# A change to a kernel

A Trainium2 kernel in Tile. Each change is traced through the code before it is run; then its result is given, and at the end why.

## The inputs

From the reference program:

~~~python
D_MODEL = 1024
BATCH = 1
SEQ = 512
DEPTH = 2
GRID_W = 64
CTX_LEN = 256
N_MIXERS = 4
GROUP_WIDTH = D_MODEL // N_MIXERS
HEAD_DIM = 64
A_HEADS = GROUP_WIDTH // HEAD_DIM
A_KV_HEADS = A_HEADS // 2
WINDOW = 128
BLK = 128
B_HEADS = GROUP_WIDTH // HEAD_DIM
B_QK_DIM = HEAD_DIM // 2
C_HEADS = GROUP_WIDTH // HEAD_DIM
RET_CHUNK = 128
D_HEADS = GROUP_WIDTH // HEAD_DIM
NA_ROWS = 8
NA_COLS = 16
NA_QCB = 16
NA_KCB = 2 * NA_QCB
D_FF = 4 * D_MODEL
ROPE_BASE = 10000.0
EPS = 1e-6
NEG_INF = -1e30
IN_WIDTHS = (A_HEADS * HEAD_DIM, A_KV_HEADS * HEAD_DIM, A_KV_HEADS * HEAD_DIM,
             2 * B_HEADS * B_QK_DIM, 2 * B_HEADS * B_QK_DIM, B_HEADS * HEAD_DIM,
             C_HEADS * HEAD_DIM, C_HEADS * HEAD_DIM, C_HEADS * HEAD_DIM, C_HEADS * HEAD_DIM,
             D_HEADS * HEAD_DIM, D_HEADS * HEAD_DIM, D_HEADS * HEAD_DIM)
IN_WIDTH = sum(IN_WIDTHS)
kernel_name = 'hybrid_parallel_heads_dit_block'
~~~

The reference program's inputs, by name, type and shape:

~~~text
x: float32 [1, 512, 1024]
c: float32 [1, 1024]
ctx: float32 [1, 256, 1024]
c_ctx: float32 [1024]
w_mod: float32 [2, 1024, 6144]
b_mod: float32 [2, 6144]
norm1_g: float32 [2, 1024]
norm2_g: float32 [2, 1024]
w_in: float32 [2, 1024, 3072]
w_out: float32 [2, 1024, 1024]
a_qnorm_g: float32 [2, 64]
a_knorm_g: float32 [2, 64]
a_sink: float32 [2, 4]
b_qnorm_g: float32 [2, 32]
b_knorm_g: float32 [2, 32]
b_lambda_q1: float32 [2, 32]
b_lambda_k1: float32 [2, 32]
b_lambda_q2: float32 [2, 32]
b_lambda_k2: float32 [2, 32]
b_subln_g: float32 [2, 64]
c_decay_fwd: float32 [2, 4]
c_decay_bwd: float32 [2, 4]
c_gn_g: float32 [2, 64]
d_qnorm_g: float32 [2, 64]
d_knorm_g: float32 [2, 64]
d_rpb: float32 [2, 4, 15, 31]
w_mlp1: float32 [2, 1024, 4096]
w_mlp2: float32 [2, 4096, 1024]
~~~

## The kernel

This version passes the check below.

~~~python
import math
from contextlib import ExitStack
import numpy as np
import concourse.bass as bass
import concourse.tile as tile
from concourse import mybir
from concourse._compat import with_exitstack
F32 = mybir.dt.float32
F32R = mybir.dt.float32r
AF = mybir.ActivationFunctionType
OP = mybir.AluOpType
PSUM = bass.MemoryType.PSUM
D = 1024
NX = 512
NC_ = 256
NT = NX + NC_
DEPTH = 2
DFF = 4096
EPS = 1e-6
NEG = -1e30
KC = 8
SRC_COLS = {'a_q': 0, 'a_k': 256, 'a_v': 384, 'b_q': 512, 'b_k': 768, 'b_v': 1024,
            'c_q': 1280, 'c_k': 1536, 'c_v': 1792, 'c_g': 2048, 'd_q': 2304, 'd_k': 2560, 'd_v': 2816}
def in_tiles():
    t = []
    def add(name, base, cols):
        t.append((name, [SRC_COLS[base] + c for c in cols]))
    r64 = list(range(64))
    for r in range(2):
        add(f'aq{r}', 'a_q', [r * 64 + c for c in r64] + [(2 + r) * 64 + c for c in r64])
    add('ak', 'a_k', range(128))
    add('av', 'a_v', range(128))
    for g, parts in (('b', 'qkv'), ('c', 'qkvg'), ('d', 'qkv')):
        for u in range(2):
            for p in parts:
                add(f'{g}{p}{u}', f'{g}_{p}', range(u * 128, u * 128 + 128))
    return t
TILES = in_tiles()
TIDX = {n: i for i, (n, _) in enumerate(TILES)}
COLS = ['n1'] * 8 + ['n2'] * 8 + ['bm'] * 48 + ['aq', 'aqp', 'ak', 'akp', 'bq', 'bqp', 'bk', 'bkp', 'bs', 'cg', 'dq', 'dk']
CB = {'n1': 0, 'n2': 8, 'bm': 16}
for _i, _n in enumerate(COLS[64:]):
    CB[_n] = 64 + _i
NCOL = len(COLS)
LEAD = 0.25
MMB = 3
PTB = 2
PSB = 2
ZQ = 4
U3 = 21
WB = 4
BOOST = 100
def weave(units, ins, ats, cost_in, cost_at, tail, lead, boost):
    n = len(units)
    ready = {}
    def fill_stream():
        for i, (x, u) in enumerate(units):
            g = ins[x](u)
            done = 0
            try:
                while True:
                    done += next(g)
                    yield i + min(done / cost_in[x], 0.99)
            except StopIteration as e:
                ready[i] = e.value
            yield i + 1.0
        if tail is not None:
            done = 0
            for c in tail:
                done += c
                yield n + done / 30e3
        while True:
            yield 1e9
    fs = fill_stream()
    pos = 0.0
    for i, (x, u) in enumerate(units):
        while i not in ready:
            pos = next(fs)
        done = 0
        g = ats[x](u, *ready[i])
        while True:
            with boost():
                c = next(g, None)
            if c is None:
                break
            done += c
            goal = i + 1 + min(done / cost_at[x], 1.0) + lead
            while pos < goal:
                pos = next(fs)
    if tail is not None:
        for _ in tail:
            pass
@with_exitstack
def body(ctx: ExitStack, tc, A):
    nc = tc.nc
    V, S, G, T, SY = nc.vector, nc.scalar, nc.gpsimd, nc.tensor, nc.sync
    cons = ctx.enter_context(tc.tile_pool(name="cons", bufs=1))
    main = ctx.enter_context(tc.tile_pool(name="main", bufs=1))
    wp = ctx.enter_context(tc.tile_pool(name="wp", bufs=2))
    pp = ctx.enter_context(tc.tile_pool(name="pp", bufs=1, space=PSUM))
    dr = ctx.enter_context(tc.tile_pool(name="dr", bufs=1, space=bass.MemoryType.DRAM))
    cnt = [0]
    def nm(p):
        cnt[0] += 1
        return f"{p}{cnt[0]}"
    def psmm():
        return pp.tile([128, 512], F32, name=nm("mm"), tag="mm", bufs=MMB)
    def pst():
        return pp.tile([128, 512], F32, name=nm("pt"), tag="pt", bufs=PTB)
    def pso():
        return pp.tile([128, 512], F32, name=nm("po"), tag="po", bufs=1)
    def pss():
        return pp.tile([128, 512], F32, name=nm("ps"), tag="ps", bufs=PSB)
    S.preload_act_table_set("natural_log_exp_and_others")
    ident = cons.tile([128, 128], F32, name="ident")
    SY.dma_start(out=ident, in_=A['ident'])
    gcols = {}
    for G, w in ((1, D), (2, 64), (4, 32)):
        t = cons.tile([128, G], F32, name=f"gcol{G}")
        V.memset(t, 0.0)
        for i in range(G):
            V.memset(t[128 // G * i:128 // G * (i + 1), i:i + 1], 1.0 / w)
        gcols[G] = t
    zcol = cons.tile([128, 1], F32, name="zcol")
    V.memset(zcol, 0.0)
    epsc = cons.tile([128, 1], F32, name="epsc")
    V.memset(epsc, EPS)
    colc = cons.tile([128, 2, NCOL], F32, name="colc")
    SY.dma_start(out=colc, in_=A['cols'])
    cc = cons.tile([128, 2, 8], F32, name="cc")
    SY.dma_start(out=cc, in_=A['cc'])
    rowb = cons.tile([128, 2, 12 + 128], F32, name="rowb")
    SY.dma_start(out=rowb, in_=A['rowb'])
    ce = cons.tile([128, 2, 8], F32, name="ce")
    S.activation(ce, cc, AF.Exp, scale=-1.0)
    V.tensor_scalar(ce, ce, 1.0, None, op0=OP.add)
    V.reciprocal(ce, ce)
    sil = cons.tile([128, 8, 2], F32, name="sil")
    V.tensor_tensor(sil.rearrange("p k v -> p v k"), ce, cc, op=OP.mult)
    sel2 = cons.tile([128, 2, 2], F32, name="sel2")
    V.memset(sel2, 0.0)
    for v in range(2):
        V.memset(sel2[:, v, v:v + 1], 1.0)
    def rstd(ps, sq, n, G):
        J = n // 128
        st = ps[0][0][:, 0:J * G]
        for j in range(J):
            T.matmul(st[:, G * j:G * j + G], lhsT=sq[:, 128 * j:128 * j + 128], rhs=gcols[G], start=True, stop=True)
        e3 = cons.tile([128, 32], F32, name=nm("e3"), tag="rs", bufs=4)[:, 0:J * G]
        e4 = cons.tile([128, 32], F32, name=nm("e4"), tag="rs", bufs=4)[:, 0:J * G]
        S.activation(e3, st, AF.Ln, bias=epsc)
        S.activation(e3, e3, AF.Exp, scale=-0.5)
        V.scalar_tensor_tensor(e4, st, EPS, e3, op0=OP.add, op1=OP.mult)
        V.tensor_tensor(e4, e4, e3, op=OP.mult)
        V.scalar_tensor_tensor(e4, e4, -3.0, e3, op0=OP.add, op1=OP.mult)
        S.activation(sq[:, 0:n].rearrange("p (c r) -> p c r", r=128 // G), e4.unsqueeze(2).to_broadcast([128, J * G, 128 // G]), AF.Copy)
        for ap, s, l in ps:
            for j in range(l // 128):
                T.transpose(ap[:, 128 * j:128 * j + 128], sq[:, s + 128 * j:s + 128 * j + 128], ident)
    def split(src, hi, lo):
        S.activation(hi, src, AF.Copy)
        V.tensor_tensor(lo, src, hi.bitcast(F32), op=OP.subtract)
    def wload(src):
        res = []
        for c in range(0, 1024, 512):
            r = wp.tile([128, 512], F32, name=nm("wr"), tag="wr", bufs=3)
            SY.dma_start(out=r, in_=src[:, c:c + 512])
            hi = wp.tile([128, 512], F32R, name=nm("wh"), tag="wh", bufs=WB)
            lo = wp.tile([128, 512], F32R, name=nm("wl"), tag="wl", bufs=WB)
            split(r, hi, lo)
            res.append((hi.rearrange("p (k m) -> p k m", m=128), lo.rearrange("p (k m) -> p k m", m=128)))
        return res
    xd = None
    def halves(n):
        r = [(0, 512)]
        if n > 512:
            r.append((512, n - 512))
        return r
    def drain(g):
        try:
            while True:
                next(g)
        except StopIteration as e:
            return e.value
    def gemm(w, act, n):
        outs = [(psmm()[:, :l], s, l) for s, l in halves(n)]
        for p, s, l in outs:
            for hf, (whi, wlo) in enumerate(w):
                for k in range(4):
                    ah, al = act[4 * hf + k]
                    T.matmul(p, lhsT=whi[:, k], rhs=ah[:, s:s + l], start=(hf + k == 0), stop=False)
                    T.matmul(p, lhsT=whi[:, k], rhs=al[:, s:s + l], start=False, stop=False)
                    T.matmul(p, lhsT=wlo[:, k], rhs=ah[:, s:s + l], start=False, stop=(4 * hf + k == 7))
                    if k % 2 == 1:
                        yield 6 * l * 0.43
        return outs
    def u3(p):
        return main.tile([128, 768], F32, name=nm(p), tag="u3", bufs=U3)
    def u3r(p):
        return main.tile([128, 768], F32R, name=nm(p), tag="u3", bufs=U3)
    def zq(pool):
        return pool.tile([128, 768], F32, name=nm("zq"), tag="zq", bufs=ZQ)
    def zm(pool):
        return pool.tile([128, 768], F32, name=nm("zm"), tag="zm", bufs=2)
    def mod_cols(L, modc, row, c0, n):
        p2 = pst()
        for j in range(n):
            T.transpose(p2[:, 2 * j:2 * j + 2], row[:, 128 * j:128 * j + 128], ident[0:2, 0:2])
        V.tensor_tensor(modc[:, c0:c0 + n, :], p2[:, 0:2 * n].rearrange("p (j v) -> p j v", v=2),
                        colc[:, L, 16 + c0:16 + c0 + n].unsqueeze(2).to_broadcast([128, n, 2]), op=OP.add)
    def mods_first(modc):
        for nb in range(8):
            p = psmm()
            for a, l in ((0, 768), (768, 768), (1536, 512)):
                r = main.tile([128, 768], F32, name=nm("w0"), tag="h", bufs=16)
                SY.dma_start(out=r[:, :l], in_=A['wmod0'][nb, :, a:a + l])
                for j in range(l // 256):
                    k = a // 256 + j
                    T.matmul(p[0:2, 0:256], lhsT=sil[:, k, :], rhs=r[:, 256 * j:256 * j + 256], start=(k == 0), stop=(k == 7))
            row = wp.tile([2, 512], F32, name=nm("mrow"), tag="wr", bufs=3)
            S.activation(row[:, 0:256], p[0:2, 0:256], AF.Copy)
            mod_cols(0, modc, row, 2 * nb, 2)
    def mods_pe(L, modc, blocks):
        for nb in blocks:
            p = psmm()
            for k in range(8):
                r = wp.tile([128, 512], F32, name=nm("wr"), tag="wr", bufs=3)
                SY.dma_start(out=r, in_=A['wmod'][L, nb, k // 2][:, 512 * (k % 2):512 * (k % 2) + 512])
                T.matmul(p[0:2, :], lhsT=sil[:, k, :], rhs=r, start=(k == 0), stop=(k == 7))
                yield 858
            row = wp.tile([2, 512], F32, name=nm("mrow"), tag="wr", bufs=3)
            S.activation(row, p[0:2, :], AF.Copy)
            mod_cols(L, modc, row, 4 * nb, 4)
            yield 500
    def mods_dve(L, modc, blocks, pool):
        for nb in blocks:
            acc = pool.tile([128, 2, 512], F32, name=nm("acc"), tag="acc", bufs=2)
            for kk in range(4):
                r = pool.tile([128, 1024], F32, name=nm("wm"), tag="wm", bufs=2)
                SY.dma_start(out=r, in_=A['wmod'][L, nb, kk])
                r2 = r.rearrange("p (k m) -> p k m", m=512)
                for j in range(2):
                    k = 2 * kk + j
                    for v in range(2):
                        if k == 0:
                            V.tensor_scalar(acc[:, v], r2[:, j], sil[:, k, v:v + 1], None, op0=OP.mult)
                        else:
                            V.scalar_tensor_tensor(acc[:, v], r2[:, j], sil[:, k, v:v + 1], acc[:, v], op0=OP.mult, op1=OP.add)
                if kk < 3:
                    yield 0
            p = pst()
            for v in range(2):
                T.matmul(p[0:2, :], lhsT=sel2[:, v, :], rhs=acc[:, v], start=(v == 0), stop=(v == 1))
            row = wp.tile([2, 512], F32, name=nm("mrow"), tag="wr", bufs=3)
            S.activation(row, p[0:2, :], AF.Copy)
            mod_cols(L, modc, row, 4 * nb, 4)
            yield 0
    def sqacc(pool, acc, xk, n, first):
        if first:
            S.activation(acc[:, :n], xk, AF.Square)
        else:
            sq = zq(pool)
            S.activation(sq[:, :n], xk, AF.Square)
            V.tensor_tensor(acc[:, :n], acc[:, :n], sq[:, :n], op=OP.add)
    def nacc():
        return main.tile([128, 768], F32, name=nm("nacc"), tag="nacc", bufs=1)
    def norm(pool, acc, xt, n, gcol, modc, base):
        ps = [(pss()[:, :l], s, l) for s, l in halves(n)]
        rstd(ps, acc, n, 1)
        y = zm(pool)
        for p, s, l in ps:
            S.activation(y[:, s:s + l], p, AF.Copy)
        gs = cons.tile([128, 8, 2], F32, name=nm("gs"), tag="gs", bufs=2)
        V.tensor_scalar(gs, modc[:, base + 8:base + 16, :], 1.0, -0.5, op0=OP.add, op1=OP.mult)
        V.tensor_tensor(gs, gs, gcol.unsqueeze(2).to_broadcast([128, 8, 2]), op=OP.mult)
        h = []
        for k in range(KC):
            u = zq(pool)
            V.tensor_tensor(u[:, :n], xt(k)[:, :n], y[:, :n], op=OP.mult)
            for v, (s, l) in enumerate(halves(n)):
                V.tensor_scalar(u[:, s:s + l], u[:, s:s + l], gs[:, k, v:v + 1], modc[:, base + k, v:v + 1],
                                op0=OP.mult, op1=OP.add)
            hh = main.tile([128, 768], F32R, name=nm("hh"), tag="h", bufs=16)
            hl = main.tile([128, 768], F32R, name=nm("hl"), tag="h", bufs=16)
            split(u[:, :n], hh[:, :n], hl[:, :n])
            h.append((hh, hl))
        return h
    prev_x = None
    modcs = [cons.tile([128, 48, 2], F32, name=f"modc{L}") for L in range(DEPTH)]
    for L in range(DEPTH):
        last = L == DEPTH - 1
        nq = NX if last else NT
        lam_init = 0.8 - 0.6 * math.exp(-0.3 * L)
        cl = colc[:, L, :]
        rb = rowb[:, L, :]
        modc = modcs[L]
        att = ExitStack()
        ap_ = att.enter_context(tc.tile_pool(name=f"att{L}", bufs=1))
        if prev_x is None:
            xts = []
            for c in range(8):
                t = u3("x")
                SY.dma_start(out=t, in_=A['xT'][:, c, :])
                xts.append(t)
            xsrc = A['xT']
            mods_first(modc)
        else:
            xts = prev_x
            xsrc = xd
        if prev_x is None:
            acc1 = nacc()
            for k in range(KC):
                sqacc(ap_, acc1, xts[k], NT, k == 0)
        h = norm(ap_, acc1, lambda k: xts[k], NT, cl[:, 0:8], modc, 0)
        def col(n):
            return cl[:, CB[n]:CB[n] + 1]
        gsc = cons.tile([128, 12], F32, name=nm("gsc"), tag="gsc", bufs=2)
        GI = {}
        for i, (n, f) in enumerate((('aq', -0.5 / 8), ('aqp', -0.5 / 8), ('ak', -0.5), ('akp', -0.5),
                                    ('bq', -0.5 * 32 ** -0.5), ('bqp', -0.5 * 32 ** -0.5), ('bk', -0.5), ('bkp', -0.5),
                                    ('bs', -0.5 * (1.0 - lam_init)), ('cg', -0.5), ('dq', -0.5 / 8), ('dk', -0.5))):
            V.tensor_scalar(gsc[:, i:i + 1], col(n), f, None, op0=OP.mult)
            GI[n] = gsc[:, i:i + 1]
        lt = cons.tile([128, 64], F32, name=nm("lt"), tag="lt", bufs=2)
        ls = cons.tile([128, 3], F32, name=nm("ls"), tag="ls", bufs=2)
        V.tensor_tensor(lt[:, 0:32], rb[:, 12:44], rb[:, 44:76], op=OP.mult)
        V.tensor_tensor(lt[:, 32:64], rb[:, 76:108], rb[:, 108:140], op=OP.mult)
        V.tensor_reduce(ls[:, 0:2], lt.rearrange("p (a b) -> p a b", b=32), axis=mybir.AxisListType.X, op=OP.add)
        S.activation(ls[:, 0:2], ls[:, 0:2], AF.Exp)
        V.tensor_scalar(ls[:, 2:3], ls[:, 0:1], ls[:, 1:2], lam_init, op0=OP.subtract, op1=OP.add)
        nlam = cons.tile([128, 1], F32, name=nm("nlam"), tag="nlam", bufs=2)
        V.tensor_scalar(nlam, ls[:, 2:3], -1.0, None, op0=OP.mult)
        lg = cons.tile([128, 8], F32, name=nm("lg"), tag="lg", bufs=2)
        lsg_emit(nc, cons, nm, rb[:, 4:12], lg)
        nlg = cons.tile([128, 8], F32, name=nm("nlg"), tag="nlg", bufs=2)
        V.tensor_scalar(nlg, lg, -1.0, None, op0=OP.mult)
        of = [None] * 8
        def oft(c):
            of[c] = u3("of")
            return of[c]
        def inproj(name, n):
            return (yield from gemm(wload(A['win'][L, TIDX[name]]), h, n))
        def perm(ap):
            return ap[:, 0:512].rearrange("p (b r c) -> p r b c", b=4, r=8, c=16)
        def nat(ap):
            return ap.rearrange("p (r b c) -> p r b c", b=4, r=8, c=16)
        def hltile(nn):
            return u3r(nn)
        def ropetab(kind, gc, gp):
            t = ap_.tile([128, 2, 512], F32, name=nm("rt"), tag="grp", bufs=3)
            SY.dma_start(out=t, in_=A['rope' + kind])
            V.tensor_scalar(t[:, 0], t[:, 0], gc, None, op0=OP.mult)
            V.tensor_scalar(t[:, 1], t[:, 1], gp, None, op0=OP.mult)
            return t
        def qk(name, n, G, tab=None, gc=None, mask=None, permute=False):
            ps = yield from inproj(name, n)
            sq, t = zq(ap_), zq(ap_)
            for p, s, l in ps:
                if permute and s == 0:
                    S.activation(perm(sq), nat(p), AF.Square)
                else:
                    S.activation(sq[:, s:s + l], p, AF.Square)
            for p, s, l in ps:
                if tab is not None and s == 0:
                    sh = zq(ap_)
                    V.stream_shuffle(sh[:, 0:512], p, mask)
                    V.tensor_tensor(t[:, 0:512], p, tab[:, 0], op=OP.mult)
                    V.tensor_tensor(sh[:, 0:512], sh[:, 0:512], tab[:, 1], op=OP.mult)
                    V.tensor_tensor(t[:, 0:512], t[:, 0:512], sh[:, 0:512], op=OP.add)
                elif permute and s == 0:
                    S.activation(perm(t), nat(p), AF.Copy, scale=gc)
                else:
                    S.activation(t[:, s:s + l], p, AF.Copy, scale=gc)
            yield 0
            rstd(ps, sq, n, G)
            yield n * 1.7
            for p, s, l in ps:
                V.tensor_tensor(t[:, s:s + l], t[:, s:s + l], p, op=OP.mult)
            hi, lo = hltile("qh"), hltile("ql")
            split(t[:, :n], hi[:, :n], lo[:, :n])
            yield 0
            return hi, lo
        def vt(name, permute=False):
            ps = yield from inproj(name, NT)
            raw = zq(ap_)
            for p, s, l in ps:
                if permute and s == 0:
                    S.activation(perm(raw), nat(p), AF.Copy)
                else:
                    S.activation(raw[:, s:s + l], p, AF.Copy)
            vv = ap_.tile([128, 2, 6, 128], F32R, name=nm("vv"), tag="v", bufs=2)
            for s, l in halves(NT):
                p = pst()
                j0, nj = s // 128, l // 128
                for j in range(nj):
                    T.transpose(p[:, 128 * j:128 * j + 128], raw[:, s + 128 * j:s + 128 * j + 128], ident)
                pv = p[:, :l].rearrange("p (j h c) -> p h j c", h=2, c=64)
                split(pv, vv[:, :, j0:j0 + nj, 0:64], vv[:, :, j0:j0 + nj, 64:128])
                yield l
            return vv
        def mm3(out, lh, ll, rh, rl, start, stop):
            T.matmul(out, lhsT=lh, rhs=rh, start=start, stop=False)
            T.matmul(out, lhsT=lh, rhs=rl, start=False, stop=False)
            T.matmul(out, lhsT=ll, rhs=rh, start=False, stop=stop)
        def pvmm(po, c0, l, vv, hh, t, ph, pl, start, stop):
            if stop:
                T.matmul(po[0:64, c0:c0 + l], lhsT=vv[:, hh, t, 0:64], rhs=pl, start=False, stop=False)
            T.matmul(po[:, c0:c0 + l], lhsT=vv[:, hh, t], rhs=ph, start=start, stop=stop)
            if not stop:
                T.matmul(po[0:64, c0:c0 + l], lhsT=vv[:, hh, t, 0:64], rhs=pl, start=False, stop=False)
        def evac_t(po, l):
            ev = ap_.tile([64, 512], F32, name=nm("ev"), tag="PT", bufs=4)
            S.activation(ev[:, :l], po[64:128, :l], AF.Copy)
            return ev
        def ptile():
            return ap_.tile([128, 768], F32, name=nm("P"), tag="P", bufs=4)
        def smalls():
            return cons.tile([128, 16], F32, name=nm("sm"), tag="sm", bufs=8)
        def ptt():
            return (ap_.tile([128, 512], F32R, name=nm("pth"), tag="PT", bufs=4),
                    ap_.tile([128, 512], F32R, name=nm("ptl"), tag="PT", bufs=4))
        def rowmax(dst, src, init, acc):
            V.tensor_tensor_reduce(dst, src, zcol.to_broadcast([128, src.shape[-1]]), 1.0, init, OP.add, OP.max, acc)
        def band_pair(items, sinks):
            sm = smalls()
            psc = pss()
            res = []
            for i, (n, q, k, mask) in enumerate(items):
                qs = slice(128 * n, 128 * n + 128)
                mm3(psc[:, 256 * i:256 * i + 256], q[0][:, qs], q[1][:, qs], k[0][:, 512:768], k[1][:, 512:768], True, True)
            yield 700
            for i, (n, q, k, mask) in enumerate(items):
                win = [] if n >= 4 else [t for t in (n - 1, n, n + 1) if 0 <= t < 4]
                w = 128 * len(win)
                P = ptile()
                rowmax(P[:, w:w + 256], psc[:, 256 * i:256 * i + 256], NEG if sinks is None else sinks[:, i:i + 1], sm[:, i:i + 1])
                if w:
                    qs = slice(128 * n, 128 * n + 128)
                    ks = slice(128 * win[0], 128 * win[0] + w)
                    ps = pss()
                    mm3(ps[:, :w], q[0][:, qs], q[1][:, qs], k[0][:, ks], k[1][:, ks], True, True)
                    V.tensor_tensor_reduce(P[:, :w], ps[:, :w], mask, 1.0, sm[:, i:i + 1], OP.add, OP.max, sm[:, 2 + i:3 + i])
                    yield 450
                res.append((P, win + [4, 5], w))
            ms = sm[:, 2:4] if res[0][2] else sm[:, 0:2]
            V.tensor_scalar(sm[:, 4:6], ms, -1.0, None, op0=OP.mult)
            for i, (P, _, w) in enumerate(res):
                S.activation(P[:, :w + 256], P[:, :w + 256], AF.Exp, bias=sm[:, 4 + i:5 + i], accum_out=sm[:, 6 + i:7 + i])
            if sinks is not None:
                V.tensor_tensor(sm[:, 10:12], sm[:, 4:6], sinks, op=OP.add)
                S.activation(sm[:, 10:12], sm[:, 10:12], AF.Exp)
                V.tensor_tensor(sm[:, 6:8], sm[:, 6:8], sm[:, 10:12], op=OP.add)
            V.reciprocal(sm[:, 12:14], sm[:, 6:8])
            for i, (P, _, w) in enumerate(res):
                S.activation(P[:, :w + 256], P[:, :w + 256], AF.Copy, scale=sm[:, 12 + i:13 + i])
            yield 0
            return [(P, kts) for P, kts, _ in res]
        nblk = 4 if last else 6
        m16 = [(i + 16) % 32 for i in range(32)]
        m8 = [i ^ 8 for i in range(32)]
        tabs = {}
        def grptile():
            return ap_.tile([128, 1024], F32, name=nm("gp"), tag="grp", bufs=3)
        def in_a(_):
            tabq, tabk = ropetab('A', GI['aq'], GI['aqp']), ropetab('A', GI['ak'], GI['akp'])
            k = yield from qk('ak', NT, 2, tabk, GI['ak'], m16)
            v = yield from vt('av')
            q = []
            for r in range(2):
                q.append((yield from qk(f'aq{r}', nq, 2, tabq, GI['aq'], m16)))
            return q, k, v
        def at_a(_, q, k, v):
            vv = v
            amask = grptile()
            SY.dma_start(out=amask[:, 0:384], in_=A['amask'])
            o = [oft(0), oft(1)]
            for n in range(nblk):
                po = pso()
                for g in range(2):
                    rows = slice(64 * g, 64 * g + 64)
                    kr = (k[0][rows], k[1][rows])
                    am = amask[:, {0: 128}.get(n, 0):{3: 256}.get(n, 384)]
                    Ps = yield from band_pair([(n, (q[r][0][rows], q[r][1][rows]), kr, am) for r in range(2)],
                                              rb[:, 2 * g:2 * g + 2])
                    kts = Ps[0][1]
                    for i in range(0, len(kts), 2):
                        kk = kts[i:i + 2]
                        pt = pst()
                        for a in range(len(kk)):
                            for r in range(2):
                                T.transpose(pt[:, 256 * a + 128 * r:256 * a + 128 * r + 128],
                                            Ps[r][0][:, 128 * (i + a):128 * (i + a) + 128], ident)
                        pth, ptl = ptt()
                        l = 256 * len(kk)
                        split(pt[:, :l], pth[:, :l], ptl[:, :l])
                        for a, t in enumerate(kk):
                            cs = slice(256 * a, 256 * a + 256)
                            pvmm(po, 256 * g, 256, vv, g, t, pth[:, cs], ptl[:, cs], i + a == 0, i + a == len(kts) - 1)
                        yield 540 * len(kk)
                ev = evac_t(po, 512)
                for g in range(2):
                    for r in range(2):
                        c = 256 * g + 128 * r
                        V.tensor_tensor(o[r][64 * g:64 * g + 64, 128 * n:128 * n + 128], po[0:64, c:c + 128],
                                        ev[:, c:c + 128], op=OP.add)
        def headnorm(raw, n):
            sq = zm(ap_)
            S.activation(sq[:, :n], raw[:, :n], AF.Square)
            ps = [(pss()[:, :l], s, l) for s, l in halves(n)]
            rstd(ps, sq, n, 2)
            return ps
        def in_b(u):
            if u == 0:
                tabs['b'] = ropetab('B', GI['bq'], GI['bqp']), ropetab('B', GI['bk'], GI['bkp'])
            tabq, tabk = tabs['b']
            k = yield from qk(f'bk{u}', NT, 4, tabk, GI['bk'], m8)
            v = yield from vt(f'bv{u}')
            q = yield from qk(f'bq{u}', nq, 4, tabq, GI['bq'], m8)
            return q, k, v
        def at_b(u, q, k, v):
            vv = v
            raw = oft(2 + u)
            for hh in range(2):
                st = []
                for j in range(2):
                    m = 32 * (2 * hh + j)
                    qs = u3r("qs")
                    ks = u3r("ks")
                    for i in range(4):
                        SY.dma_start(out=qs[32 * i:32 * i + 32, :nq].bitcast(F32), in_=q[i // 2][m:m + 32, :nq].bitcast(F32))
                        SY.dma_start(out=ks[32 * i:32 * i + 32, :].bitcast(F32), in_=k[i % 2][m:m + 32, :].bitcast(F32))
                    st.append((qs, ks))
                rows = slice(64 * hh, 64 * hh + 64)
                for n2 in range(nblk // 2):
                    Ps = []
                    lo_k = 0 if n2 < 2 else 512
                    nk = 768 - lo_k
                    for n in (2 * n2, 2 * n2 + 1):
                        sm = smalls()
                        qsl = slice(128 * n, 128 * n + 128)
                        psc = pss()
                        for j in range(2):
                            T.matmul(psc[:, 256 * j:256 * j + 256], lhsT=st[j][0][:, qsl], rhs=st[j][1][:, 512:768], start=True, stop=True)
                        Pj = []
                        for j in range(2):
                            P = ptile()
                            rowmax(P[:, 512 - lo_k:768 - lo_k], psc[:, 256 * j:256 * j + 256], NEG, sm[:, j:j + 1])
                            if lo_k == 0:
                                ps = pss()
                                T.matmul(ps, lhsT=st[j][0][:, qsl], rhs=st[j][1][:, 0:512], start=True, stop=True)
                                rowmax(P[:, 0:512], ps, sm[:, j:j + 1], sm[:, 2 + j:3 + j])
                            Pj.append(P)
                        V.tensor_scalar(sm[:, 6:8], sm[:, 2:4] if lo_k == 0 else sm[:, 0:2], -1.0, None, op0=OP.mult)
                        yield 330
                        for j in range(2):
                            S.activation(Pj[j][:, :nk], Pj[j][:, :nk], AF.Exp, bias=sm[:, 6 + j:7 + j], accum_out=sm[:, 4 + j:5 + j])
                        V.reciprocal(sm[:, 8:10], sm[:, 4:6])
                        V.tensor_scalar(sm[:, 10:11], sm[:, 9:10], nlam, None, op0=OP.mult)
                        S.activation(Pj[0][:, :nk], Pj[0][:, :nk], AF.Copy, scale=sm[:, 8:9])
                        V.scalar_tensor_tensor(Pj[0][:, :nk], Pj[1][:, :nk], sm[:, 10:11], Pj[0][:, :nk], op0=OP.mult, op1=OP.add)
                        Ps.append(Pj[0])
                        yield 330
                    po = pso()
                    kts = list(range(lo_k // 128, 6))
                    for i in range(0, len(kts), 2):
                        pt = pst()
                        for a in range(2):
                            for b in range(2):
                                T.transpose(pt[:, 256 * a + 128 * b:256 * a + 128 * b + 128],
                                            Ps[b][:, 128 * (i + a):128 * (i + a) + 128], ident)
                        pth, ptl = ptt()
                        split(pt, pth, ptl)
                        for a in range(2):
                            cs = slice(256 * a, 256 * a + 256)
                            t = kts[i + a]
                            pvmm(po, 0, 256, vv, hh, t, pth[:, cs], ptl[:, cs], i + a == 0, i + a == len(kts) - 1)
                        yield 1080
                    ev = evac_t(po, 256)
                    V.tensor_tensor(raw[rows, 256 * n2:256 * n2 + 256], po[0:64, 0:256], ev[:, 0:256], op=OP.add)
            for p, s, l in headnorm(raw, nq):
                V.scalar_tensor_tensor(raw[:, s:s + l], raw[:, s:s + l], GI['bs'], p, op0=OP.mult, op1=OP.mult)
        def cqk(name, n, sc):
            ps = yield from inproj(name, n)
            t = zq(ap_)
            for p, s, l in ps:
                S.activation(t[:, s:s + l], p, AF.Copy, scale=sc)
            hi, lo = hltile("cqh"), hltile("cql")
            split(t[:, :n], hi[:, :n], lo[:, :n])
            return hi, lo
        def in_c(u):
            k = yield from cqk(f'ck{u}', NT, 1.0)
            v = yield from vt(f'cv{u}')
            q = yield from cqk(f'cq{u}', nq, 0.125)
            ps = yield from inproj(f'cg{u}', nq)
            gt, ge = u3("gt"), zq(ap_)
            for p, s, l in ps:
                S.activation(ge[:, s:s + l], p, AF.Exp, scale=-1.0)
                S.activation(gt[:, s:s + l], p, AF.Copy)
            V.tensor_scalar(ge[:, :nq], ge[:, :nq], 1.0, None, op0=OP.add)
            V.reciprocal(ge[:, :nq], ge[:, :nq])
            V.scalar_tensor_tensor(gt[:, :nq], gt[:, :nq], GI['cg'], ge[:, :nq], op0=OP.mult, op1=OP.mult)
            yield 0
            return q, k, v, gt
        def at_c(u, q, k, v, gt):
            vv = v
            raw = oft(4 + u)
            for hh in range(2):
                hd = 2 * u + hh
                rows = slice(64 * hh, 64 * hh + 64)
                lf, nlb = lg[:, hd:hd + 1], nlg[:, 4 + hd:5 + hd]
                tb = grptile()
                tx = ap_.tile([128, 2, 512], F32, name=nm("tx"), tag="grp", bufs=3)
                SY.dma_start(out=tb[:, 0:896], in_=A['dd'][:, 0:896])
                SY.dma_start(out=tx.rearrange("p t i -> p (t i)"), in_=A['dd'][:, 896:1920])
                tn = zm(ap_)
                V.tensor_scalar(tn[:, 0:128], tb[:, 384:512], 0.0, lf, op0=OP.max, op1=OP.mult)
                V.tensor_scalar(tb[:, 384:512], tb[:, 384:512], 0.0, nlb, op0=OP.min, op1=OP.mult)
                V.tensor_tensor(tb[:, 384:512], tb[:, 384:512], tn[:, 0:128], op=OP.add)
                S.activation(tb[:, 384:512], tb[:, 384:512], AF.Exp)
                V.tensor_tensor(tb[:, 384:512], tb[:, 384:512], ident, op=OP.add)
                S.activation(tb[:, 0:384], tb[:, 0:384], AF.Exp, scale=nlb)
                S.activation(tb[:, 512:896], tb[:, 512:896], AF.Exp, scale=lf)
                for t in range(2):
                    tw = zm(ap_)
                    SY.dma_start(out=tw[:, 0:512], in_=A['dd'][:, 1920 + 512 * t:2432 + 512 * t])
                    S.activation(tw[:, 0:512], tw[:, 0:512], AF.Exp, scale=nlb)
                    S.activation(tx[:, t], tx[:, t], AF.Exp, scale=lf)
                    V.tensor_tensor(tx[:, t], tx[:, t], tw[:, 0:512], op=OP.add)
                qh, ql, kh, kl = (t[rows] for t in (*q, *k))
                for part in range(1 if last else 2):
                    l = 512 if part == 0 else 256
                    qs = slice(512 * part, 512 * part + l)
                    kts = [4, 5, 0, 1, 2, 3] if part == 0 else [4, 5]
                    po = pso()
                    for i, t in enumerate(kts):
                        p = pss()
                        ks = slice(128 * t, 128 * t + 128)
                        mm3(p[:, :l], kh[:, ks], kl[:, ks], qh[:, qs], ql[:, qs], True, True)
                        yield 3 * l * .43
                        if part == 0:
                            dk = tx[:, t - 4] if t >= 4 else tb[:, 384 - 128 * t:384 - 128 * t + 512]
                        else:
                            dk = tb[:, 384 - 128 * (t - 4):384 - 128 * (t - 4) + 256]
                        P = ptile()
                        V.tensor_tensor(P[:, :l], p[:, :l], dk, op=OP.mult)
                        pth, ptl = ptt()
                        split(P[:, :l], pth[:, :l], ptl[:, :l])
                        pvmm(po, 0, l, vv, hh, t, pth[:, :l], ptl[:, :l], i == 0, i == len(kts) - 1)
                        yield 3 * l * .43
                    ev = evac_t(po, l)
                    V.tensor_tensor(raw[rows, qs], po[0:64, :l], ev[:, :l], op=OP.add)
            V.tensor_tensor(gt[:, :nq], gt[:, :nq], raw[:, :nq], op=OP.mult)
            for p, s, l in headnorm(raw, nq):
                V.tensor_tensor(raw[:, s:s + l], gt[:, s:s + l], p, op=OP.mult)
        def in_d(u):
            k = yield from qk(f'dk{u}', NT, 2, None, GI['dk'], None, True)
            v = yield from vt(f'dv{u}', True)
            q = yield from qk(f'dq{u}', nq, 2, None, GI['dq'], None, True)
            return q, k, v
        def at_d(u, q, k, v):
            vv = v
            od = oft(6 + u)
            for hh in range(2):
                hd = 2 * u + hh
                rows = slice(64 * hh, 64 * hh + 64)
                bt = grptile()
                SY.dma_start(out=bt[:, 0:896], in_=A['dbias'][L, hd])
                dm = {0: bt[:, 0:256], 1: bt[:, 256:640], 2: bt[:, 256:640], 3: bt[:, 640:896], 4: None, 5: None}
                qr, kr = (q[0][rows], q[1][rows]), (k[0][rows], k[1][rows])
                for n2 in range(nblk // 2):
                    Pb = yield from band_pair([(n, qr, kr, dm[n]) for n in (2 * n2, 2 * n2 + 1)], None)
                    slots = []
                    for t in ([4, 5, 0, 1, 2, 3]):
                        has = [b for b in range(2) if t in Pb[b][1]]
                        if has:
                            slots.append((t, has))
                    po = pso()
                    groups, cur, used = [], [], 0
                    for t, has in slots:
                        if used + len(has) > 4:
                            groups.append(cur)
                            cur, used = [], 0
                        cur.append((t, has, used))
                        used += len(has)
                    groups.append(cur)
                    ns = len(slots)
                    si = 0
                    for gr in groups:
                        pt = pst()
                        l = 0
                        for t, has, off in gr:
                            for i, b in enumerate(has):
                                j = Pb[b][1].index(t)
                                T.transpose(pt[:, 128 * (off + i):128 * (off + i) + 128],
                                            Pb[b][0][:, 128 * j:128 * j + 128], ident)
                                l = 128 * (off + i) + 128
                        pth, ptl = ptt()
                        split(pt[:, :l], pth[:, :l], ptl[:, :l])
                        for t, has, off in gr:
                            cs = slice(128 * off, 128 * (off + len(has)))
                            pvmm(po, 128 * has[0], 128 * len(has), vv, hh, t, pth[:, cs], ptl[:, cs], si == 0, si == ns - 1)
                            si += 1
                        yield 1080
                    ev = evac_t(po, 256)
                    if n2 < 2:
                        dst = od[rows, 0:512].rearrange("p (r b c) -> p b r c", b=4, r=8, c=16)[:, 2 * n2:2 * n2 + 2]
                        src = [x[0:64, 0:256].rearrange("p (b r c) -> p b r c", b=2, r=8, c=16) for x in (po, ev)]
                        V.tensor_tensor(dst, src[0], src[1], op=OP.add)
                    else:
                        V.tensor_tensor(od[rows, 512:768], po[0:64, 0:256], ev[:, 0:256], op=OP.add)
        units = [('a', 0), ('b', 0), ('b', 1), ('c', 0), ('c', 1), ('d', 0), ('d', 1)]
        ins = {'a': in_a, 'b': in_b, 'c': in_c, 'd': in_d}
        ats = {'a': at_a, 'b': at_b, 'c': at_c, 'd': at_d}
        per = (7800 if not last else 5200)
        cost_in = {'a': 4.2 * per, 'b': 3.2 * per, 'c': 4.1 * per, 'd': 3.2 * per}
        cost_at = {x: (c if not last else c * .82) for x, c in {'a': 38e3, 'b': 21e3, 'c': 19e3, 'd': 21e3}.items()}
        weave(units, ins, ats, cost_in, cost_at, mods_pe(0, modc, range(4, 12)) if L == 0 else None, LEAD, lambda: tc.high_priority(offset=BOOST))
        att.close()
        mlp = ExitStack()
        mp = mlp.enter_context(tc.tile_pool(name=f"mlp{L}", bufs=1))
        osp = []
        for c in range(8):
            hi = main.tile([128, 768], F32R, name=nm("oh"), tag="h", bufs=16)
            lo = main.tile([128, 768], F32R, name=nm("ol"), tag="h", bufs=16)
            split(of[c][:, :nq], hi[:, :nq], lo[:, :nq])
            osp.append((hi, lo))
        xts = [None] * 8
        acc2 = nacc()
        for m in range(8):
            xr = u3("xr")
            SY.dma_start(out=xr[:, :nq], in_=xsrc[:, m, :nq])
            ps = drain(gemm(wload(A['wout'][L, m]), osp, nq))
            xts[m] = u3("x")
            for v, (p, s, l) in enumerate(ps):
                V.scalar_tensor_tensor(xts[m][:, s:s + l], p, modc[:, 16 + m, v:v + 1], xr[:, s:s + l],
                                       op0=OP.mult, op1=OP.add)
            sqacc(mp, acc2, xts[m][:, :nq], nq, m == 0)
        h2 = norm(mp, acc2, lambda k: xts[k], nq, cl[:, 8:16], modc, 24)
        if not last:
            xd = dr.tile([128, 8, 768], F32, name="xd")
        md = mods_dve(L + 1, modcs[L + 1], range(12), mp) if not last else iter(())
        for Q in range(4):
            mid = []
            for f in range(8):
                ps = drain(gemm(wload(A['w1'][L, 8 * Q + f]), h2, nq))
                next(md, None)
                r = zq(mp)
                for p, s, l in ps:
                    S.activation(r[:, s:s + l], p, AF.Relu)
                S.activation(r[:, :nq], r[:, :nq], AF.Square)
                hi = u3r("mh")
                lo = mp.tile([128, 768], F32R, name=nm("ml"), tag="mid", bufs=10)
                V.tensor_copy(hi[:, :nq], r[:, :nq])
                V.tensor_tensor(lo[:, :nq], r[:, :nq], hi[:, :nq].bitcast(F32), op=OP.subtract)
                mid.append((hi, lo))
            for m in range(8):
                ps = drain(gemm(wload(A['w2'][L, Q, m]), mid, nq))
                next(md, None)
                for v, (p, s, l) in enumerate(ps):
                    xx = xts[m][:, s:s + l]
                    V.scalar_tensor_tensor(xx, p, modc[:, 40 + m, v:v + 1], xx, op0=OP.mult, op1=OP.add)
                if Q == 3:
                    if not last:
                        if m == 0:
                            acc1 = nacc()
                        sqacc(mp, acc1, xts[m][:, :], NT, m == 0)
                    if last:
                        SY.dma_start(out=A['out'][:, m, :], in_=xts[m][:, 0:512])
                    else:
                        SY.dma_start(out=xd[:, m, :], in_=xts[m][:, :])
        prev_x = xts
        for _ in md:
            pass
        mlp.close()
def lsg_emit(nc, pool, nm, src, dst):
    V, S = nc.vector, nc.scalar
    n = src.shape[-1]
    def t(p):
        return pool.tile([128, n], F32, name=nm(p), tag="lsg", bufs=8)
    e, s, q, r = t("le"), t("ls"), t("lq"), t("lr")
    V.tensor_scalar(s, src, -1.0, None, op0=OP.mult)
    V.tensor_tensor(s, s, src, op=OP.min)
    S.activation(e, s, AF.Exp)
    V.tensor_scalar(s, e, 2.0, None, op0=OP.add)
    V.reciprocal(s, s)
    V.tensor_tensor(s, s, e, op=OP.mult)
    V.tensor_tensor(q, s, s, op=OP.mult)
    terms = 9
    V.memset(r, 2.0 / (2 * terms + 1))
    for i in range(terms - 1, -1, -1):
        V.tensor_tensor(r, r, q, op=OP.mult)
        V.tensor_scalar(r, r, 2.0 / (2 * i + 1), None, op0=OP.add)
    V.tensor_tensor(r, r, s, op=OP.mult)
    V.tensor_scalar(s, src, 0.0, None, op0=OP.min)
    V.tensor_tensor(dst, s, r, op=OP.subtract)
def _consts():
    f = np.float32
    c = {'ident': np.eye(128, dtype=f)}
    pos = np.arange(NX)
    rc = np.stack([(pos // 64), (pos % 64)]).astype(f)
    def rope(dh, reps):
        half = dh // 4
        fr = (f(10000.0) ** (-np.arange(half, dtype=f) / f(half))).astype(f)
        cos, sin = np.zeros((dh, NX), f), np.zeros((dh, NX), f)
        for a in range(2):
            ang = (rc[a][None, :] * fr[:, None]).astype(f)
            co, si = np.cos(ang.astype(np.float64)).astype(f), np.sin(ang.astype(np.float64)).astype(f)
            b = a * 2 * half
            cos[b:b + half] = co
            cos[b + half:b + 2 * half] = co
            sin[b:b + half] = -si
            sin[b + half:b + 2 * half] = si
        return np.ascontiguousarray(np.stack([np.tile(cos, (reps, 1)), np.tile(sin, (reps, 1))], 1))
    c['ropeA'] = rope(64, 2)
    c['ropeB'] = rope(32, 4)
    q = np.arange(128)[:, None]
    k = np.arange(128)[None, :]
    prev = np.where(k >= q, 0.0, NEG)
    nxt = np.where(k <= q, 0.0, NEG)
    z = np.zeros((128, 128))
    c['amask'] = np.concatenate([prev, z, nxt], 1).astype(f)
    i = np.arange(512)
    u = np.concatenate([np.arange(-384, 512), i + 256, i + 128, i - 512, i - 640])[None, :]
    c['dd'] = (u - np.arange(128)[:, None]).astype(f)
    return c
def _dbias_index():
    bad = 15 * 31
    qr, qc = np.arange(128) // 16, np.arange(128) % 16
    def blk(n, t):
        kr, kc = np.arange(128) // 16, np.arange(128) % 16 + 16 * t
        qcol = qc + 16 * n
        cs = np.clip(qcol - 8, 0, 48)
        dr = kr[None, :] - qr[:, None] + 7
        dc = np.clip(kc[None, :] - qcol[:, None] + 15, 0, 30)
        ok = (kc[None, :] >= cs[:, None]) & (kc[None, :] < cs[:, None] + 16)
        return np.where(ok, dr * 31 + dc, bad)
    return np.concatenate([blk(0, 0), blk(0, 1), blk(1, 0), blk(1, 1), blk(1, 2), blk(3, 2), blk(3, 3)], 1)
def _pack(inp):
    f = np.float32
    g = {k: np.asarray(v) for k, v in inp.items()}
    a = dict(_consts())
    xT = np.concatenate([g['x'][0], g['ctx'][0]], 0).T
    a['xT'] = np.ascontiguousarray(xT.reshape(8, 128, NT).transpose(1, 0, 2))
    a['cc'] = np.ascontiguousarray(np.stack([g['c'][0].reshape(8, 128).T, g['c_ctx'].reshape(8, 128).T], 1))
    perm = np.array([c for _, cols in TILES for c in cols])
    wi = g['w_in'][:, :, perm].reshape(DEPTH, 8, 128, 24, 128).transpose(0, 3, 2, 1, 4)
    a['win'] = np.ascontiguousarray(wi).reshape(DEPTH, 24, 128, 1024)
    rp = np.arange(1024)
    ar = []
    for r in range(2):
        for gg in range(2):
            ar += list(range((2 * gg + r) * 64, (2 * gg + r) * 64 + 64))
    rp[:256] = ar
    wo = g['w_out'][:, rp, :].reshape(DEPTH, 8, 128, 8, 128).transpose(0, 3, 2, 1, 4)
    a['wout'] = np.ascontiguousarray(wo).reshape(DEPTH, 8, 128, 1024)
    w1 = g['w_mlp1'].reshape(DEPTH, 8, 128, 32, 128).transpose(0, 3, 2, 1, 4)
    a['w1'] = np.ascontiguousarray(w1).reshape(DEPTH, 32, 128, 1024)
    w2 = g['w_mlp2'].reshape(DEPTH, 4, 8, 128, 8, 128).transpose(0, 1, 4, 3, 2, 5)
    a['w2'] = np.ascontiguousarray(w2).reshape(DEPTH, 4, 8, 128, 1024)
    wm = g['w_mod'].reshape(DEPTH, 4, 2, 128, 12, 512).transpose(0, 4, 1, 3, 2, 5)
    a['wmod'] = np.ascontiguousarray(wm).reshape(DEPTH, 12, 4, 128, 1024)
    w0 = g['w_mod'][0, :, :2048].reshape(8, 128, 8, 256).transpose(2, 1, 0, 3)
    a['wmod0'] = np.ascontiguousarray(w0).reshape(8, 128, 2048)
    cols = np.zeros((128, DEPTH, NCOL), f)
    def part(n):
        half = n // 4
        i = np.arange(n)
        return (i // (2 * half)) * 2 * half + (i % (2 * half) + half) % (2 * half)
    for l in range(DEPTH):
        cols[:, l, 0:8] = g['norm1_g'][l].reshape(8, 128).T
        cols[:, l, 8:16] = g['norm2_g'][l].reshape(8, 128).T
        cols[:, l, 16:64] = g['b_mod'][l].reshape(48, 128).T
        for n, src, d in (('aq', 'a_qnorm_g', 64), ('ak', 'a_knorm_g', 64), ('bq', 'b_qnorm_g', 32), ('bk', 'b_knorm_g', 32)):
            v = g[src][l]
            cols[:, l, CB[n]] = np.tile(v, 128 // d)
            cols[:, l, CB[n + 'p']] = np.tile(v[part(d)], 128 // d)
        for n, src in (('bs', 'b_subln_g'), ('cg', 'c_gn_g'), ('dq', 'd_qnorm_g'), ('dk', 'd_knorm_g')):
            cols[:, l, CB[n]] = np.tile(g[src][l], 2)
    a['cols'] = cols
    row = np.concatenate([g['a_sink'], g['c_decay_fwd'], g['c_decay_bwd'], g['b_lambda_q1'], g['b_lambda_k1'],
                          g['b_lambda_q2'], g['b_lambda_k2']], 1)
    a['rowb'] = np.ascontiguousarray(np.broadcast_to(row[None], (128,) + row.shape))
    idx = _dbias_index()
    rpb = g['d_rpb'].reshape(DEPTH, 4, 15 * 31)
    rpb = np.concatenate([rpb, np.full((DEPTH, 4, 1), NEG, f)], 2)
    a['dbias'] = np.ascontiguousarray(rpb[:, :, idx])
    return a
def kernel(**inputs):
    import concourse.bacc as _bacc
    from concourse.bass_utils import run_bass_kernel_spmd as _run
    nc = _bacc.Bacc("TRN2", target_bir_lowering=False, num_devices=1)
    arrays, A = {}, {}
    for n, a in _pack(inputs).items():
        a = np.ascontiguousarray(a)
        arrays[f"in_{n}_dram"] = a
        A[n] = nc.dram_tensor(f"in_{n}_dram", a.shape, mybir.dt.from_np(a.dtype), kind="ExternalInput").ap()
    A['out'] = nc.dram_tensor("out_0_dram", (128, 8, NX), F32, kind="ExternalOutput").ap()
    with tile.TileContext(nc) as tc:
        body(tc, A)
    r = _run(nc, [arrays], core_ids=[0])
    o = np.asarray(r.results[0]["out_0_dram"])
    return np.ascontiguousarray(o.transpose(2, 1, 0).reshape(1, NX, D))
~~~

## The check

Each version is built for the chip and then run in the instruction-level simulator with its race detector on. The run must end, and the outputs must be finite and agree with the reference within bounds. A version can fail by a data race, a semaphore race, a deadlock, NaN or inf, wrong values, a read of memory that it has not written, or a refusal by the build. The simulator fills memory that was never written with NaN and refuses most reads of bytes that still belong to an earlier tile. Tile gives a tile its slot at its first write; tiles of one tag take their slots in the order in which the code first writes them, while other ready work may be reordered; a deadlock over slots is found when the kernel is built.

## Change 1, to the kernel above

~~~diff
--- before.py
+++ after.py
@@ -47,7 +47,11 @@
 PTB = 2
 PSB = 2
 ZQ = 4
-U3 = 21
+U3 = 22
+MID = 9
+PB = 4
+PTS = 4
+WR = 3
 WB = 4
 BOOST = 100
 def weave(units, ins, ats, cost_in, cost_at, tail, lead, boost):
@@ -163,7 +167,7 @@
     def wload(src):
         res = []
         for c in range(0, 1024, 512):
-            r = wp.tile([128, 512], F32, name=nm("wr"), tag="wr", bufs=3)
+            r = wp.tile([128, 512], F32, name=nm("wr"), tag="wr", bufs=WR)
             SY.dma_start(out=r, in_=src[:, c:c + 512])
             hi = wp.tile([128, 512], F32R, name=nm("wh"), tag="wh", bufs=WB)
             lo = wp.tile([128, 512], F32R, name=nm("wl"), tag="wl", bufs=WB)
@@ -217,18 +221,18 @@
                 for j in range(l // 256):
                     k = a // 256 + j
                     T.matmul(p[0:2, 0:256], lhsT=sil[:, k, :], rhs=r[:, 256 * j:256 * j + 256], start=(k == 0), stop=(k == 7))
-            row = wp.tile([2, 512], F32, name=nm("mrow"), tag="wr", bufs=3)
+            row = wp.tile([2, 512], F32, name=nm("mrow"), tag="wr", bufs=WR)
             S.activation(row[:, 0:256], p[0:2, 0:256], AF.Copy)
             mod_cols(0, modc, row, 2 * nb, 2)
     def mods_pe(L, modc, blocks):
         for nb in blocks:
             p = psmm()
             for k in range(8):
-                r = wp.tile([128, 512], F32, name=nm("wr"), tag="wr", bufs=3)
+                r = wp.tile([128, 512], F32, name=nm("wr"), tag="wr", bufs=WR)
                 SY.dma_start(out=r, in_=A['wmod'][L, nb, k // 2][:, 512 * (k % 2):512 * (k % 2) + 512])
                 T.matmul(p[0:2, :], lhsT=sil[:, k, :], rhs=r, start=(k == 0), stop=(k == 7))
                 yield 858
-            row = wp.tile([2, 512], F32, name=nm("mrow"), tag="wr", bufs=3)
+            row = wp.tile([2, 512], F32, name=nm("mrow"), tag="wr", bufs=WR)
             S.activation(row, p[0:2, :], AF.Copy)
             mod_cols(L, modc, row, 4 * nb, 4)
             yield 500
@@ -251,7 +255,7 @@
             p = pst()
             for v in range(2):
                 T.matmul(p[0:2, :], lhsT=sel2[:, v, :], rhs=acc[:, v], start=(v == 0), stop=(v == 1))
-            row = wp.tile([2, 512], F32, name=nm("mrow"), tag="wr", bufs=3)
+            row = wp.tile([2, 512], F32, name=nm("mrow"), tag="wr", bufs=WR)
             S.activation(row, p[0:2, :], AF.Copy)
             mod_cols(L, modc, row, 4 * nb, 4)
             yield 0
@@ -263,7 +267,7 @@
             S.activation(sq[:, :n], xk, AF.Square)
             V.tensor_tensor(acc[:, :n], acc[:, :n], sq[:, :n], op=OP.add)
     def nacc():
-        return main.tile([128, 768], F32, name=nm("nacc"), tag="nacc", bufs=1)
+        return u3("nacc")
     def norm(pool, acc, xt, n, gcol, modc, base):
         ps = [(pss()[:, :l], s, l) for s, l in halves(n)]
         rstd(ps, acc, n, 1)
@@ -409,16 +413,16 @@
             if not stop:
                 T.matmul(po[0:64, c0:c0 + l], lhsT=vv[:, hh, t, 0:64], rhs=pl, start=False, stop=False)
         def evac_t(po, l):
-            ev = ap_.tile([64, 512], F32, name=nm("ev"), tag="PT", bufs=4)
+            ev = ap_.tile([64, 512], F32, name=nm("ev"), tag="PT", bufs=PTS)
             S.activation(ev[:, :l], po[64:128, :l], AF.Copy)
             return ev
         def ptile():
-            return ap_.tile([128, 768], F32, name=nm("P"), tag="P", bufs=4)
+            return ap_.tile([128, 768], F32, name=nm("P"), tag="P", bufs=PB)
         def smalls():
             return cons.tile([128, 16], F32, name=nm("sm"), tag="sm", bufs=8)
         def ptt():
-            return (ap_.tile([128, 512], F32R, name=nm("pth"), tag="PT", bufs=4),
-                    ap_.tile([128, 512], F32R, name=nm("ptl"), tag="PT", bufs=4))
+            return (ap_.tile([128, 512], F32R, name=nm("pth"), tag="PT", bufs=PTS),
+                    ap_.tile([128, 512], F32R, name=nm("ptl"), tag="PT", bufs=PTS))
         def rowmax(dst, src, init, acc):
             V.tensor_tensor_reduce(dst, src, zcol.to_broadcast([128, src.shape[-1]]), 1.0, init, OP.add, OP.max, acc)
         def band_pair(items, sinks):
@@ -749,7 +753,7 @@
                     S.activation(r[:, s:s + l], p, AF.Relu)
                 S.activation(r[:, :nq], r[:, :nq], AF.Square)
                 hi = u3r("mh")
-                lo = mp.tile([128, 768], F32R, name=nm("ml"), tag="mid", bufs=10)
+                lo = mp.tile([128, 768], F32R, name=nm("ml"), tag="mid", bufs=MID)
                 V.tensor_copy(hi[:, :nq], r[:, :nq])
                 V.tensor_tensor(lo[:, :nq], r[:, :nq], hi[:, :nq].bitcast(F32), op=OP.subtract)
                 mid.append((hi, lo))
~~~

### Trace

1. The hunks, in order.
 - Constants: `U3 = 22` replaces 21; `MID = 9`, `PB = 4`, `PTS = 4`, `WR = 3` are new.
 - `wload`: tag `wr` takes `bufs=WR`.
 - `mods_first`, `mods_pe`, `mods_dve`: the `wr` and `mrow` tiles take `bufs=WR`.
 - `nacc`: the tile moves from its own tag `nacc` (1 slot, pool `main`) to tag `u3` through `u3("nacc")`.
 - `evac_t`, `ptile`, `ptt`: tags `PT` and `P` take `PTS` and `PB`.
 - MLP: tag `mid` goes from 10 slots to `MID`.
 No PSUM tag, semaphore call, shape or index is edited.

2. Literal replacements. `WR` is 3, `PB` is 4 and `PTS` is 4, the same values as the literals they replace. Could one of the names be rebound? The body uses `Pb`, `P`, `PTB`, `PSB` and `WB`, all different identifiers. The `wr` pool uses in all four functions agree at 3. These hunks alter nothing.

3. Space. A `[128, 768]` fp32 tile takes 3072 bytes per partition. Pool `main` loses 3072 for tag `nacc` and gains 3072 for the twenty-second `u3` slot, a net of 0. Each `mlp{L}` pool loses 3072. The `att{L}` pools are unchanged. The footprint nowhere grows.

4. Definition and contents of the accumulator. `def u3(p)` stands above `nacc` in `body`, and returns `[128, 768]`, F32, the old shape and dtype. The first writer is `S.activation(acc[:, :n], xk, AF.Square)` under `first`. Could a column left from an old `u3` tile be read? In layer 0 `n` is 768 for both accumulators. In layer 1 `acc2` uses `nq = 512`: `sqacc` writes 512 columns, and `rstd(ps, acc, n, 1)` reads `sq[:, 128 * j:...]` for j = 0..3 and rewrites `sq[:, 0:n]`. Layer 1's `acc1` comes from Q == 3 of layer 0, written with `NT` = 768 and read by `norm(..., NT, ...)`. Every byte read is written under the same tile.
 The tag already mixes F32 and F32R (`u3` and `u3r`); the accumulator itself stays F32 with `gcols` and `ident` also F32, so operand pairs are as before.

5. First-write order in layer 0's start. The eight `x` tiles are loaded, then `sqacc(..., k == 0)` writes the accumulator: 9 of 22 slots. `norm` reads `xts` and `acc1`; afterwards none of the nine is used again, because the residual is reloaded by `SY.dma_start(out=xr[:, :nq], in_=xsrc[:, m, :nq])`. Attention starts with 13 free slots and gains 9 when `norm` has finished. `norm` needs no later `u3` tile, so this wait closes.

6. Attention, live `u3` tiles in code order. `weave` lets the fill run up to `goal = i + 1 + ... + lead`, which ends near i + 2.25.
 - Unit a: q and k hold 6, `of` 2, b0 holds 4, the start of b1 about 2: 14.
 - Unit b1: `of` 4, its q and k 4, `qs`/`ks` 4, c0 holds 5 including `gt`, c1's k 2: 19.
 - Unit c1: `of` 6, its own 5, d0 4, d1 2: 17.
 - Unit d1: `of` 8 plus 4: 12.
 The `hh = 1` copies of `qs`/`ks` follow the last code readers of `hh = 0`, so they reuse those slots. Does an accumulator sit in this span? `acc1` has its last reader in `rstd` before attention, and `acc2` is first written after it. The peak of about 19 has 22 slots.

7. Output projection. `acc2 = nacc()` is called before the loop, but the slot comes at the first write, so the order is xr0, x0, acc2, xr1, x1, and so on. Does xr1, now behind acc2 in the tag, close a cycle? acc2's write waits for x0, which waits for the `gemm` of m = 0, `modc` and xr0; none needs xr1. The loads lose some run-ahead, no more.
 The eight `of` tiles were last read by `split(of[c][:, :nq], ...)` before the loop. Live at m = 7 are 8 `x`, 1 accumulator and 1 `xr`: 10.
 `sqacc` with `m > 0` uses `zq` from `mp`, 4 slots, unchanged.

8. The MLP's `u3` count. Live are 8 `x` and, at the end of each f loop, 8 `mh`: 16. The `acc2` tile ended in `norm` before `h2`. At Q == 3, m == 0 in layer 0, `acc1 = nacc()` is first written while all eight `mh` are still needed for m = 1..7: 8 + 8 + 1 = 17 of 22. Its write depends on x0 updated by w2 of m = 0, whose operands are already placed. For m = 7 nothing new is needed. No cycle.
 On entering layer 1, 8 `x` and `acc1` are live, as in step 5; the DMA writes `xd[:, m, :]` read the `x` tiles and Tile's tracked dependencies hold the release until they are done.

9. `mid` at 9. Each Q creates `lo` for f = 0..7, and every w2 `gemm` reads all eight, so 8 must coexist; 9 suffices. For Q = 1, f = 0 takes the ninth slot; f = 1 must wait for Q = 0's lo0, whose last reader is the w2 `gemm` at m = 7.
 Could that `gemm` wait on f = 1? It precedes it in code and uses only Q = 0's `mid`, its weights and its `mm` PSUM tiles. The `mm` tiles of the w1 products follow in tag order, so they cannot take its turn. At Q = 3 the pattern is the same, with no successor. The loss is overlap: one `lo` ahead instead of two.

10. Cross-tag cycles. Take the earliest instruction in code order that has not been issued. A later tile cannot have taken its slot, since each tag is first written in code order. The slot must then be held by an earlier tile that is still needed, and steps 6 to 9 show the changed tags never have their full count so held: 19 and 17 of 22, 8 of 9. The hardware waits follow from Tile's tracked dependencies on reused slots, so recycling a slot from `nacc` to `qh` or `mh` is ordered like any other `u3` reuse.

11. Values. The arithmetic, the PSUM groups and their start/stop flags are untouched; `rstd` still transposes fp32 `sq` into `ps` after its statistics were read. The accumulator's contents match step 4.

12. Forecast. No fault was found on any schedule. The riskiest new access is `acc1`'s first write at Q == 3 into the shared `u3` tag while eight `x` and eight `mh` are live; `U3 = 22` leaves five slots. The second is `mid` at 9, closed by the eight-trip f loop. The version should pass, perhaps with slightly different overlap.

Verdict before the run: it passes the check (chance of passing: 95 in 100).

### Result

The version passed the check.

## Why change 1 passed

A near version deadlocked:

~~~text
DeadlockException: Deadlock detected!
Tile ml1485_6841 (needed by I-6843, InstTensorTensor from kernel.py::755) is waiting for a slot of tag 'mid' of pool 'mlp0' (bufs=5); all of that tag's slots are held by ml1421_6449, ml1433_6525, ml1445_6601, ml1460_6688, ml1473_6765.
Tile wh1536_7156 (needed by I-7158, InstActivation from kernel.py::162) is waiting for a slot of tag 'wh' of pool 'wp' (bufs=4); all of that tag's slots are held by wh1517_7015, wh1524_7080, wh1527_7086, wh1533_7150.
Tile mrow1551_7289 (needed by I-7290, InstActivation from kernel.py::256) is waiting for a slot of tag 'wr' of pool 'wp' (bufs=3); all of that tag's slots are held by wr1535_7154, wr1541_7218, wr1544_7224.
[cut]
~~~

From that version to this one (the hunks that bear on the fault; 5 others are left out):

~~~diff
--- before.py
+++ after.py
@@ -48,6 +48,9 @@
 PSB = 2
 ZQ = 4
-U3 = 26
-MID = 5
+U3 = 22
+MID = 9
+PB = 4
+PTS = 4
+WR = 3
 WB = 4
 BOOST = 100
~~~

Among the tags whose slot count changed, `mid` is the tightest. In each `Q`, the loop `for f in range(8)` creates eight `lo` tiles. All eight stay in `mid`, because every `gemm(wload(A['w2'][L, Q, m]), mid, nq)` reads `act[4 * hf + k]` over all eight, up to m = 7. Eight slots are therefore the minimum. `MID = 9` meets it, with one slot to spare where the old literal gave two.

The near version had `MID = 5`. Its message shows a sixth `ml` tile in pool `mlp0` waiting while five others hold every slot. Those five are released only after the w2 `gemm` calls, and these need the sixth tile: a cycle. The waits on `wh` and `wr` are likely consequences; the printed message is cut. The rule follows from the code's lifetimes, and the message confirms it.

The other changed risk is the accumulator in tag `u3`. At `Q == 3` eight `x`, eight `mh` and `acc1` make 17 of 22 slots. The attention peak is about 19. Pool `main` stays level, since 21 + 1 slots became 22. The printed hunk does not touch `nacc`, but five hunks are left out, so it does not show whether the near version already had the move. `WR`, `PB` and `PTS` equal the literals they replace.

On a chip. No chip run of this version is shown, and a pass in the simulator leaves that open.

The trace in hindsight. The forecast was right. Step 9 decided it: eight `lo` tiles must coexist and nine slots hold them, and the near version's five-slot deadlock confirms the need. Steps 6 to 8 recount correctly at 19, 10 and 17 `u3` tiles, and step 3's net of 0 in `main` holds. The pass settles the doubt over `acc1` and `acc2` queueing in `u3`. Step 6's 14 and 19 rest on an estimate of how far the `weave` fill has run, which the three spare slots cover.

To carry over. When a change lowers the slot count of a tag whose tiles are collected in a list and all read by a later loop, count the tiles that must live until that loop's last trip and compare it with the new count. When a tile moves into a shared tag, add it to the live count at its first write.
